# A change to a kernel

A Trainium2 kernel in Tile. Each change is traced through the code before it is run; then its result is given, and at the end why.

## The inputs

From the reference program:

~~~python
D_MODEL = 1024
BATCH = 1
SEQ = 1024
DEPTH = 1
GRID_W = 64
CTX_LEN = 256
NA_HEADS = 8
NA_DH = 64
NA_W = NA_HEADS * NA_DH
NA_KH = 8
NA_KW = 16
GDN_HEADS = 4
GDN_DK = 128
GDN_DV = 128
GDN_W = GDN_HEADS * GDN_DV
GDN_QKV_W = 2 * GDN_HEADS * GDN_DK + GDN_W
GDN_CHUNK = 64
CONV_K = 5
ROPE_AXIS_DIM = GDN_DK // 2
ROPE_BASE = 10000.0
EPS = 1e-6
MIX_W = NA_W + GDN_W
IN_WIDTHS = (NA_W, NA_W, NA_W, NA_W, GDN_QKV_W, GDN_W, 2 * GDN_HEADS, 2 * GDN_HEADS)
IN_DIM = sum(IN_WIDTHS)
IN_SPLITS = tuple(int(s) for s in np.cumsum(IN_WIDTHS)[:-1])
kernel_name = 'hybrid_natten_gdn_diffusion_block'
_drawn_inputs = setup_inputs
def setup_inputs(seed: int = 0) -> dict:
    key = jax.random.key(seed)
    ks = jax.random.split(key, 16)
    f32 = jnp.float32
    nrm = lambda kk, shape, s: jax.random.normal(kk, shape, f32) * s
    x = nrm(ks[0], (BATCH, SEQ, D_MODEL), 1.0)
    c = nrm(ks[1], (BATCH, D_MODEL), 1.0)
    ctx = nrm(ks[2], (BATCH, CTX_LEN, D_MODEL), 1.0)
    c_ctx = nrm(ks[3], (D_MODEL,), 1.0)
    w_ada = nrm(ks[4], (DEPTH, D_MODEL, 3 * D_MODEL), 0.5 * D_MODEL ** -0.5)
    b_ada = nrm(ks[5], (DEPTH, 3 * D_MODEL), 0.01)
    g_pre = 1.0 + nrm(ks[6], (DEPTH, D_MODEL), 0.02)
    g_post = 1.0 + nrm(ks[7], (DEPTH, D_MODEL), 0.02)
    w_in = nrm(ks[8], (DEPTH, D_MODEL, IN_DIM), D_MODEL ** -0.5)
    conv_w = nrm(ks[9], (DEPTH, CONV_K, GDN_QKV_W), CONV_K ** -0.5)
    rpb = nrm(ks[10], (DEPTH, NA_HEADS, 2 * NA_KH - 1, 2 * NA_KW - 1), 0.1)
    A_log = jnp.log(jax.random.uniform(ks[11], (DEPTH, 2, GDN_HEADS), f32, 1.0, 16.0))
    dt = jnp.exp(jax.random.uniform(ks[12], (DEPTH, 2, GDN_HEADS), f32,
                                    math.log(1e-3), math.log(1e-1)))
    dt_bias = dt + jnp.log(-jnp.expm1(-dt))
    gdn_norm_w = 1.0 + nrm(ks[13], (DEPTH, GDN_DV), 0.02)
    w_out = nrm(ks[14], (DEPTH, MIX_W, D_MODEL), MIX_W ** -0.5)
    return {'x': x, 'c': c, 'ctx': ctx, 'c_ctx': c_ctx, 'w_ada': w_ada, 'b_ada': b_ada,
            'g_pre': g_pre, 'g_post': g_post, 'w_in': w_in, 'conv_w': conv_w, 'rpb': rpb,
            'A_log': A_log, 'dt_bias': dt_bias, 'gdn_norm_w': gdn_norm_w, 'w_out': w_out}
def setup_inputs(seed=0):
    import zlib
    import numpy as np
    out = dict(_drawn_inputs(seed))
    spreads = {}
    factors = {'b_ada': 4.821, 'g_pre': 6.551, 'g_post': 8.0, 'rpb': 8.0, 'gdn_norm_w': 8.0}
    for name, (base, spread) in spreads.items():
        noise = np.random.default_rng([zlib.crc32(name.encode()), seed]).standard_normal(out[name].shape)
        drawn = base * np.exp(spread * noise) if base else spread * noise
        out[name] = jnp.asarray(drawn.astype(out[name].dtype))
    for name, factor in factors.items():
        out[name] = (out[name] * factor).astype(out[name].dtype)
    return out
~~~

## The kernel

This version passes the check below. Parts that the changes do not touch are left out, as marked.

~~~python
import math
from contextlib import ExitStack
import ml_dtypes
import numpy as np
import concourse.bass as bass
import concourse.tile as tile
from concourse import mybir
from concourse._compat import with_exitstack
F32 = mybir.dt.float32
F32R = mybir.dt.float32r
I32 = mybir.dt.int32
AF = mybir.ActivationFunctionType
ALU = mybir.AluOpType
AX = mybir.AxisListType
PSUM = bass.MemoryType.PSUM
DRAM = bass.MemoryType.DRAM
P = 128
D = 1024
S = 1024
CT = 256
KC = 8
EPS = 1e-6
NEG = -1.0e30
NCOLS = (24, 32, 32, 24)
KCOL0 = (0, 8, 24, 40)
GCOL0 = (8, 0, 0, 0)
CTYPE = (0, 1, 1, 2)
GW = 497
RPB_FRONT = 136
RPB_LEN = 136 + 3720 + 136
SKEW = RPB_LEN + 240
# ... lines 32 to 70 left out
MOFF = {}
# ... lines 72 to 76 left out
MTOT = _o
W_PARTS = ([((1288, 248), (4096, 16)), ((0, P), (512, P)), ((1024, 264),)]
           + [((c, P),) for c in [1536] + [P * j + o for j in range(1, 4) for o in (0, 512, 1536)]
              + [2048 + P * j for j in range(12)] + [3584 + P * j for j in range(4)]])
W_OFF = {}
# ... lines 82 to 85 left out
def by_partition(w):
    return w.reshape(KC, P, -1).transpose(1, 0, 2)
# ... lines 88 to 111 left out
def bc(ap, shape):
    return ap.to_broadcast(shape)
MERGES = "0l 0t 1l 0z 0u 1t 0w 2l 0e 1z 1u 2t 1w 3l 1e 2z 2u 3t 2w 2e 3z 3u 3w 3e"
W_ORDER = [0, 3, 1, 2, 4, 5, 6, 7]
class K:
    def __init__(self, tc, I, out, dbg=None):
        self.tc, self.nc, self.I, self.out = tc, tc.nc, I, out
        self.dbg = dbg or {}
        self.na_first = None
        self.gm = {}
        self.gate = self.last_pe = self.last_hh = None
        self.seq = False
    def order(self, r, before):
        self.tc.add_manual_dep(r.ins, before, mybir.DependencyInfo(mybir.DependencyClass.NoSync,
                               mybir.DependencyReason.DATA), reason="order on a queue")
    def mm(self, *a, **k):
        r = self.nc.tensor.matmul(*a, **k)
        if self.seq:
            self.pe(r)
    def load(self, dst, src, gate=None):
        r = self.nc.sync.dma_start(dst, src)
        self.last_load = r.ins.name
        gate = gate or self.gate
        if gate:
            self.order(r, gate)
    def dump(self, name, ap):
        if name in self.dbg:
            self.nc.sync.dma_start(self.dbg[name], ap)
    def rsqrt(self, pool, x, n, tag, eps):
        y = pool.tile([P, n], F32, name=f"rq_y_{tag}", tag=f"rq_y{n}")
        self.nc.gpsimd.tensor_scalar(y, x, eps, None, ALU.add)
        self.nc.gpsimd.tensor_tensor(y, y, bc(self.mhalf, [P, n]), ALU.pow)
        return y
    def setup(self, ctx):
        tc, nc, I = self.tc, self.nc, self.I
        self.cp = ctx.enter_context(tc.tile_pool(name="cp", bufs=1, side="left"))
        self.dp = ctx.enter_context(tc.tile_pool(name="dp", bufs=1, space=DRAM))
        cp = self.cp
        c128 = cp.tile([P, 3 * P + 2], F32, name="c128")
# ... lines 151 to 155 left out
        self.cols = cp.tile([P, 117], F32, name="cols")
        self.gg_dram = self.dp.tile([1, D], F32, name="gg_dram")
        self.nwh = cp.tile([P, 1], F32, name="nwh")
        self.ones = cp.tile([P, 1], F32, name="ones")
        nc.gpsimd.memset(self.ones, 1.0)
        self.mhalf = cp.tile([P, 1], F32, name="mhalf")
        nc.gpsimd.memset(self.mhalf, -0.5)
    def phase0(self):
        tc, nc, I = self.tc, self.nc, self.I
        cp = self.cp
        self.hh = self.hp.tile([P, KC, S], F32R, name="hh")
        self.hl = self.hp.tile([P, KC, S], F32R, name="hl")
        self.chh = self.hp.tile([P, KC, CT], F32R, name="chh")
        self.chl = self.hp.tile([P, KC, CT], F32R, name="chl")
        np_, vp, ps = self.np, self.vp, self.ps
        self.v_dram = self.dp.tile([4, 64, 4, 512], F32, name="v_dram")
        self.gates = np_.tile([P, 10, 16], F32, name="gates")
        self.vcx = np_.tile([P, 2, 512], F32, name="vcx")
        with tc.tile_pool(name="p0", bufs=1, side="right", reuse_waits="tile") as p0:
            vt = p0.tile([P, P], F32, name="vt")
            nc.sync.dma_start(vt[:117], I["vecs"])
            pv = ps.tile([P, 512], F32, name="pv", tag="ta", bufs=3)
# ... lines 178 to 181 left out
            th = p0.tile([P, 16], F32, name="th")
            sc = self.sc = self.np.tile([P, 8, 32], F32, name="sc")
# ... lines 184 to 188 left out
            ss = p0.tile([P, 4], F32, name="ss")
            raw = p0.tile([P, KC, 512], F32, name="raw")
            xt = {}
            g0, g1 = [2, 3, 4, 5], [6, 7, 8, 9]
            def chain(dst, src):
                self.load(dst, src)
                self.gate = self.last_load
            def load_x(t):
                x = p0.tile([P, D], F32, name=f"x{t}", tag="x", bufs=4)
                chain(x, I["x"][(t - 2) * P:(t - 1) * P, :])
                sq = p0.tile([P, D], F32, name=f"sq{t}", tag="sq", bufs=1)
                nc.scalar.activation(sq, x, AF.Square, accum_out=ss[:, t - 2:t - 1])
                xt[t] = x
            def norms(ts, rb, ss):
                n = len(ts)
                r = self.rsqrt(p0, ss, n, f"x{ts[0]}", D * EPS)
                rr = p0.tile([P, D], F32, name=f"rr{ts[0]}", tag="sq", bufs=1).rearrange("p (a b) -> p a b", b=P)
                nc.vector.tensor_scalar(rr[:, :n, :], bc(r[:, :n].unsqueeze(2), [P, n, P]), float(D) ** 0.5, None, ALU.mult)
                pt = ps.tile([P, 512], F32, name=f"prr{ts[0]}", tag="tb", bufs=2)
                for i in range(n):
                    nc.tensor.transpose(pt[:, i * P:(i + 1) * P], rr[:, i, :], self.ident)
                nc.scalar.copy(rb, pt[:, :n * P])
            def turn(t, k):
                tag, bufs = (("ta", 3), ("pj", 3))[k > 0]
                pt = ps.tile([P, 4, P], F32, name=f"pt{t}_{k}", tag=tag, bufs=bufs)
                for i in range(4):
                    nc.tensor.transpose(pt[:, i, :], xt[t][:, (k + i) * P:(k + i + 1) * P], self.ident)
                return pt
            def modulate(rw, hi, lo, k, w, rb, alt=True):
                m = hi.shape[-1]
                a, b = am[:, k, w:w + 1], ab[k // 2][:, 0, k % 2, w:w + 1]
                nc.vector.scalar_tensor_tensor(rw, rw, a, rb[:, :m], ALU.mult, ALU.mult)
                if k % 2 and alt:
                    nc.scalar.activation(rw, rw, AF.Identity, bias=b)
                    nc.scalar.copy(hi, rw)
                    nc.gpsimd.tensor_tensor(lo, rw, hi.bitcast(F32), ALU.subtract)
                else:
                    self.last_hh = nc.scalar.activation(hi, rw, AF.Identity, bias=b).ins.name
                    nc.vector.scalar_tensor_tensor(lo, rw, b, hi.bitcast(F32), ALU.add, ALU.subtract)
# ... lines 228 to 231 left out
            rbt = lambda nm: p0.tile([P, 512], F32, name=f"rb{nm}", tag="rb", bufs=2)
            rb = rbt("a")
            am = p0.tile([P, 8, 2], F32, name="am")
            ab = []
            wt = {c: p0.tile([P, KC, 2 * P], F32R, name=f"wqk_{c}") for c in "hl"}
            wv = ([], [])
            wqk = [tuple([w[:, k, P * i:P * i + P] for k in range(KC)] for w in wt.values()) for i in range(2)]
            at = lambda nm, tag, b: ps.tile([P, 512], F32, name=nm, tag=tag, bufs=b)
            pvs = {t: at(f"pv{t}_1", "pj" if t < 5 else "ta", 3) for t in g0}
            pqk = [at(f"p{c}0_0", "ta", 3) for c in "qk"]
            def ada(q):
                par = at(f"par{q}", "tb", 2)
                for k2 in range(0, KC, 2):
                    wa = p0.tile([P, 2, 2, 256], F32, name=f"wada{q}{k2}", tag="wada", bufs=7)
# ... lines 246 to 259 left out
                rows = p0.tile([P, 512], F32, name=f"rows{q}", tag="rows", bufs=1)
# ... lines 261 to 267 left out
                abh = p0.tile([P, 2, 2, 2], F32, name=f"ab{q}")
# ... lines 269 to 276 left out
            def products(q):
                ks = range(2 * q, 2 * q + 2)
                for t in g0:
                    self.mm_tok(pvs[t][:, :264], wv, 0, 264, self.nat_tok(t - 2), ks)
                    if t % 2:
                        yield
                for i in range(2):
                    self.mm_qk(pqk[i], wqk[i], i, 0, ks)
            def load_rows(src, nm, ss, tag, bufs):
                for i in range(src.shape[0] // P):
                    x = p0.tile([P, D], F32, name=f"xr{nm}{i}", tag=tag, bufs=bufs)
                    chain(x, src[i * P:i * P + P, :])
                    self.order(nc.scalar.activation(x, x, AF.Square, accum_out=ss[:, i:i + 1]), self.last_hh)
            def load_t(src, nm, tag, bufs, kk):
                r = []
                for k in range(0, KC, kk):
                    w = p0.tile([P, kk, D // kk], F32, name=f"xt{nm}{k}", tag=tag, bufs=bufs)
                    chain(w, src[:, k:k + kk, :])
                    r.extend(w[:, j, :] for j in range(kk))
                return r
            def gate_w(c0):
                w = [p0.tile([P, KC, P], F32, name=f"wg{c0}{c}", tag="wada", bufs=7).bitcast(F32R) for c in "hl"]
                for k in (0, 4):
                    self.load_w(self.wp, c0, P, f"gz{c0}{k}", load=chain, ks=range(k, k + 4), dst=[v[:, k:k + 4, :] for v in w])
                return [[v[:, k, :] for k in range(KC)] for v in w]
# ... lines 302 to 310 left out
            ss1, ssc = (p0.tile([P, n], F32, name=f"ss{n}_") for n in (4, 2))
# ... lines 312 to 352 left out
        self.g_dram = self.dp.tile([P, SKEW], F32, name="g_dram")
# ... lines 354 to 358 left out
    def res_gate(self, cv, ps, q):
        nc, I = self.nc, self.I
        n = 256 * q
        st = lambda nm: self.wp.tile([P, 512], F32, name=nm, tag="st", bufs=4)
        par = ps.tile([P, 512], F32, name=f"parg{q}", tag="ta", bufs=3)[:, :256]
# ... lines 364 to 372 left out
        rows = cv.tile([P, 256], F32, name=f"growg{q}", tag="grow", bufs=1)
# ... lines 374 to 378 left out
        pg = ps.tile([P, 512], F32, name=f"pg{q}", tag="ta", bufs=3)
# ... lines 380 to 383 left out
    def load_w(self, pool, c0, n, tag, bufs=(3, 4, 4), halves=2, load=None, ks=None, dst=None):
# ... lines 385 to 387 left out
        for k0 in [ks[0]] if ks else range(0, KC, kk):
            wt = lambda c, dt, nb: pool.tile([P, 528], dt, name=f"w{c}_{tag}_{k0}", tag=f"w{c}", bufs=nb)[
# ... lines 390 to 403 left out
    def mm_chan(self, ps, w, hh, hl, t0, n, perm=False, ks=range(KC)):
        nc = self.nc
        his, los = w
        for k in ks:
            wh, wl = his[k], los[k]
            xh, xl = hh[:, k, t0:t0 + n], hl[:, k, t0:t0 + n]
            if perm:
                xh, xl = (v.rearrange("p (a t c) -> p t a c", a=8, t=4) for v in (xh, xl))
            self.mm(ps, wh, xh, start=(k == 0), stop=False)
            self.mm(ps, wh, xl, start=False, stop=False)
            self.mm(ps, wl, xh, start=False, stop=(k == KC - 1))
    def mm_tok(self, ps, w, c0, n, xsel, ks=range(KC)):
        nc = self.nc
        his, los = w
        for k in ks:
            wh, wl = his[k][:, c0:c0 + n], los[k][:, c0:c0 + n]
            xh, xl = xsel(k)
            self.mm(ps, xh, wh, start=(k == 0), stop=False)
            self.mm(ps, xl, wh, start=False, stop=False)
            self.mm(ps, xh, wl, start=False, stop=(k == KC - 1))
    def nat_tok(self, t):
        return lambda k: (self.hh[:, k, t * P:(t + 1) * P], self.hl[:, k, t * P:(t + 1) * P])
    def ctx_tok(self, t):
        return lambda k: (self.chh[:, k, t * P:(t + 1) * P], self.chl[:, k, t * P:(t + 1) * P])
    def values(self, pool, w, n, tiles):
        for t in tiles:
            sel = self.nat_tok(t - 2) if t >= 2 else self.ctx_tok(t)
            pv = self.ps.tile([P, 512], F32, name=f"pv{t}_{n}", tag="pj", bufs=3)
            self.mm_tok(pv[:, :264], w, 0, 264, sel)
            self.values_out(t, n, pv)
    def values_out(self, t, n, pv):
        nc = self.nc
        m = 264 if n == 0 else 248
        if t >= 2:
            vt = self.wp.tile([P, 512], F32, name=f"vt{t}_{n}", tag="st", bufs=4)
# ... lines 439 to 446 left out
    def mm_qk(self, ps, w, i, gr, ks=range(KC)):
        if gr == 2:
            self.mm_chan(ps[:, :CT], w, self.chh, self.chl, 0, CT, ks=ks)
        elif i:
            self.mm_chan(ps, w, self.hh, self.hl, 512 * gr, 512, ks=ks)
        else:
            self.mm_chan(ps.rearrange("p (t a c) -> p t a c", t=4, a=8), w, self.hh, self.hl, 512 * gr, 512, perm=True,
                         ks=ks)
    def qk_out(self, p, i, gr, src):
# ... lines 456 to 458 left out
        hi, lo = (self.wp.tile([P, 512], F32R, name=f"s{c}_{'qk'[i]}{p}{gr}", tag="st", bufs=4)[:, :n] for c in "hl")
# ... lines 460 to 467 left out
    def na_proj(self, ap, ps, pairs):
        for p in pairs:
            for i in range(2):
                w = self.load_w(self.wp, 512 * i + P * p, P, f"n{'qk'[i]}{p}")
                for gr in (2, 0, 1)[1 - i:]:
                    pq = ps.tile([P, 512], F32, name=f"p{'qk'[i]}{p}_{gr}", tag="pj", bufs=3)
                    self.mm_qk(pq, w, i, gr)
                    self.qk_out(p, i, gr, pq)
                    yield
            yield from self.gate_proj(ap, ps, p, 1536 + P * p)
    def gate_proj(self, ap, ps, j, c0, w=None):
        nc = self.nc
        w = w or self.load_w(self.wp, c0, P, f"gz{j}")
        for gr in range(2):
            pz = ps.tile([P, 512], F32, name=f"pz{j}_{gr}", tag="pj", bufs=3)
            self.mm_chan(pz, w, self.hh, self.hl, 512 * gr, 512)
            z = self.wp.tile([P, 512], F32, name=f"st_z{j}{gr}", tag="st", bufs=4)
            nc.scalar.activation(z, pz, AF.Tanh, scale=0.5)
            nc.vector.scalar_tensor_tensor(z, z, 1.0, pz, ALU.add, ALU.mult)
            nc.sync.dma_start(self.z_dram[P * j:P * j + P, 512 * gr:512 * gr + 512], z)
            yield
    def na_load(self, na, p):
# ... lines 490 to 493 left out
        for hh in range(2):
            r0 = P * p + 64 * hh
            kk = na.tile([P, S + CT], F32, name=f"kk{p}_{hh}", tag=f"kk{hh}")
# ... lines 497 to 499 left out
            for i, c in enumerate("hl"):
                q = na.tile([P, S], F32, name=f"q{c}{p}_{hh}", tag=f"q{c}{hh}")
# ... lines 502 to 507 left out
        for hh in range(2):
            gt = na.tile([P, GW], F32, name=f"gt{p}_{hh}", tag=f"gt{hh}")
# ... lines 510 to 512 left out
        vv = na.tile([P, 2 * S], F32, name=f"vv{p}", tag="vv").rearrange("p (t n d) -> p t n d", t=4, n=4)
# ... lines 514 to 518 left out
    def pe(self, r):
        if self.last_pe:
            self.order(r, self.last_pe)
        self.last_pe = r.ins.name
    def na_attn(self, na, ps):
        nc = self.nc
        def load(p):
            qk, gts, vv = self.na_pairs.pop(p) if p in self.na_pairs else self.na_load(na, p)
            self.na_first = self.na_first or self.last_load
            self.na_last = self.last_load
            return qk, gts, vv
        def load_z(p, rt):
            zs[p, rt] = na.tile([P, 512], F32, name=f"zs{p}_{rt}", tag=f"zs{rt}", bufs=1)
            self.load(zs[p, rt], self.z_dram[P * p:P * p + P, 512 * rt:512 * rt + 512])
        self.gms, self.gmi = [self.nw.tile([P, 640], F32, name=f"gm{i}") for i in range(3)], 0
# ... lines 534 to 541 left out
        def values(j):
            p, rt, ct = units[j]
            if ct == 0:
                po[p, rt] = ps.tile([P, 4, P], F32, name=f"po{p}_{rt}", tag="po", bufs=1)
# ... lines 546 to 549 left out
            rs = self.nw.tile([P, 8], F32, name=f"rs{p}_{rt}", tag="rs", bufs=2)
            nc.vector.tensor_scalar(rs, sums[p, rt].rearrange("p a b -> p (a b)"), 2.0, None, ALU.mult)
            nc.vector.reciprocal(rs, rs)
            rb[j] = self.nw.tile([P, 640], F32, name=f"rb{p}_{rt}", tag="pt", bufs=3)[:, :512].rearrange(
                "p (a b) -> p a b", a=8)
            nc.gpsimd.tensor_copy(rb[j], bc(rs.unsqueeze(2), [P, 8, 64]))
        def end(j):
            p, rt, _ = units[j]
            pt = ps.tile([P, 512], F32, name=f"prt{p}_{rt}", tag="po", bufs=1)
# ... lines 559 to 569 left out
            if p == 2:
                self.clock += 4
                w = [self.pf.tile([P, n], F32, name=f"early_{t}", tag=t)[:, :D]
# ... lines 573 to 578 left out
        for i in range(2 * len(units) + 3):
            if i < 2 * len(units):
                j, hh = divmod(i, 2)
                p, rt, ct = units[j]
                if (ct, hh) == (0, 0):
                    sums[p, rt] = self.nw.tile([P, 4, 2], F32, name=f"sums{p}_{rt}", tag="sums", bufs=2)
# ... lines 585 to 598 left out
    def split_w(self, k, hi, lo):
        self.wo[k] = (hi.bitcast(F32R), lo.bitcast(F32R))
        self.split_later(self.I["w_out"][k * P:(k + 1) * P, :], hi, lo)
    def split_later(self, src, hi, lo):
        self.pieces.extend((src[:, o:o + 512], hi[:, o:o + 512], lo[:, o:o + 512]) for o in (0, 512))
        self.load_pieces()
    def load_pieces(self):
        while self.pieces and len(self.staged) < 2:
            src, hi, lo = self.pieces.pop(0)
            self.nraw += 1
            raw = self.g3.tile([P, 512], F32, name=f"raw{self.nraw}", tag="wor", bufs=2)
            self.load(raw, src, self.na_last)
            self.staged.append((self.clock, raw, hi, lo))
    def split_piece(self, n=1, wait=0):
        nc = self.nc
        self.clock += 1
        for _ in range(n):
            if not self.staged or self.clock - self.staged[0][0] < wait:
                return
            _, raw, hi, lo = self.staged.pop(0)
            self.order(nc.scalar.copy(hi.bitcast(F32R), raw), self.last_exp)
            nc.gpsimd.tensor_tensor(lo.bitcast(F32R), raw, hi, ALU.subtract)
            self.load_pieces()
    def split_m(self, k, z, o=0):
        nc = self.nc
        if k not in self.ms:
            if k == 3:
                w = self.g3.tile([P, 18, P], F32, name=f"m{k}", tag="kq", bufs=2).rearrange("p t c -> p (t c)")
                w = w[:, :D], w[:, D:2 * D]
            else:
                w = [self.g3.tile([P, 10, P], F32, name=f"m{c}{k}", tag="kt", bufs=2).rearrange("p t c -> p (t c)")[:, :D]
# ... lines 630 to 634 left out
    def na_scores(self, ps, p, rt, ct, hh, pair, sums):
# ... lines 636 to 650 left out
        sc = ps.tile([P, 1024], F32, name=f"sc{p}_{u}_{hh}", tag="sc", bufs=1)
# ... lines 652 to 659 left out
        nm = self.nw.tile([P, 1], F32, name=f"nm{p}_{u}_{hh}", tag="nm", bufs=4)
        pt = self.nw.tile([P, 640], F32, name=f"pt{p}_{u}_{hh}", tag="pt", bufs=3)
# ... lines 662 to 665 left out
    def na_turn(self, ps, nm, m, pt):
        nc = self.nc
        pc = ps.tile([P, 256], F32, name=f"tc{nm}", tag="tc", bufs=1)
        pl = ps.tile([P, 384], F32, name=f"tr{nm}", tag="tr", bufs=1)
        for cc in range(2):
            self.pe(nc.tensor.transpose(pc[:, cc * P:(cc + 1) * P], pt[:, 384 + cc * P:384 + (cc + 1) * P], self.ident))
        tcx = self.nw.tile([P, 2, P], F32, name=f"tcx{nm}", tag="tcx", bufs=3)
# ... lines 673 to 676 left out
        tl = self.nw.tile([P, 384], F32, name=f"tl{nm}", tag="tl", bufs=3)
        nc.scalar.copy(tl[:m, :], pl[:m, :])
        return tl, tcx
    def na_values(self, p, rt, ct, vv, turned, po):
        nc = self.nc
        m = 4 * NCOLS[ct]
        for cc in range(2):
            for hh in (1, 0):
                hb = 64 * hh
                self.pe(nc.tensor.matmul(po[hb:hb + 64, ct, :], self.vcx[:, cc, P * p + hb:P * p + hb + 64],
                                         turned[hh][1][:, cc, :], start=(cc == 0), stop=False, tile_position=(0, hb)))
        for rc in range(3):
            for hh in (1, 0):
                hb = 64 * hh
                self.pe(nc.tensor.matmul(po[hb:hb + 64, ct, :], vv[:m, ct, rt + rc, hb:hb + 64],
                                         turned[hh][0][:m, rc * P:(rc + 1) * P],
                                         start=False, stop=(rc == 2), tile_position=(0, hb)))
    def phase2(self):
        tc, nc, I = self.tc, self.nc, self.I
        ps = self.ps
        with tc.tile_pool(name="cv", bufs=1, side="right", reuse_waits="tile") as cv:
            self.yd = {}
            rope = cv.tile([P, 1536], F32, name="rope")
            nc.sync.dma_start(rope, I["rope"])
            self.ssq = self.cp.tile([P, 4, 8], F32, name="ssq")
            self.fill, self.ready = self.projections(cv), []
            kq, conv, toks = {}, {}, {}
            def step(h, c):
                if c in "QKV":
                    i = "QKV".index(c)
                    conv[c] = self.conv(cv, ps, 4 * i + h, f"{'qkv'[i]}{h}", i > 0)
                elif c == "p":
                    next(self.fill)
                elif c == "G":
                    self.gate_prep(cv, ps)
                elif c == "F":
                    self.delta_front(cv, ps, h, kq[h])
                elif c == "R":
                    self.res_gate(cv, ps, h)
                elif c == "T":
                    toks[h] = self.qk_tok(cv, ps, h, conv["Q"], conv["K"], rope)
                elif c == "B":
                    kq[h] = self.qk_back(cv, ps, h, toks[h])
                else:
                    for t0 in (0, 2, 6):
                        n = 2 if t0 == 0 else 4
                        pt = ps.tile([P, 4, P], F32, name=f"vtp{h}_{t0}", tag="tb", bufs=2)
                        for t in range(t0, t0 + n):
                            nc.tensor.transpose(pt[:, t - t0, :], conv["V"][:, self.col(t):self.col(t) + P], self.ident)
                        vs = self.wp.tile([P, 512], F32, name=f"vs{h}_{t0}", tag="st", bufs=4).rearrange("p (t c) -> p t c", t=4)
                        nc.scalar.activation(vs[:, :n, :], pt[:, :n, :], AF.Copy, scale=0.5)
                        nc.sync.dma_start(self.vt_dram[h][:, t0:t0 + n, :], vs[:, :n, :])
            blocks = iter(())
            for h in range(4):
                for c in "QK":
                    step(h, c)
                    next(blocks, None)
                for _ in blocks:
                    pass
                step(h - 1, "F") if h else step(h, "G")
                if h > 1:
                    blocks = self.inv_groups((h - 2,), lambda nm, n: cv.tile([P, n], F32, name=nm, tag=nm[:2]))
                for c in "RVppTppUB":
                    step(h, c)
                    next(blocks, None)
            step(3, "F")
            for _ in blocks:
                pass
    def projections(self, pool):
        for h in range(1, 4):
            yield from self.gate_proj(pool, self.ps, 4 + h, 3584 + P * h)
        yield from self.na_proj(pool, self.ps, [1])
        w = self.load_w(self.wp, [(1024, 264)], 264, "nv0", halves=4)
        for t in range(2, 12, 2):
            self.values(pool, w, 0, [t % 10, t % 10 + 1])
            yield
        self.ready.append(True)
        yield from self.na_proj(pool, self.ps, [2, 3])
    def conv(self, cv, ps, chunk, tag, has_ctx):
        nc = self.nc
        w = self.load_w(self.wp, 2048 + P * chunk, P, f"g{tag}")
        xp = cv.tile([P, 1286], F32, name=f"xp_{tag}", tag="xp", bufs=2)
        acc = cv.tile([P, 1282], F32, name=f"acc_{tag}", tag="acc", bufs=3)
        s0 = 0 if has_ctx else 258
        if has_ctx:
            nc.gpsimd.memset(xp[:, 0:2], 0.0)
        nc.gpsimd.memset(xp[:, 258:260], 0.0)
        nc.gpsimd.memset(xp[:, 1284:1286], 0.0)
        if has_ctx:
            pc = ps.tile([P, 512], F32, name=f"gpc_{tag}", tag="pj", bufs=3)
            self.mm_chan(pc[:, :CT], w, self.chh, self.chl, 0, CT)
            nc.scalar.copy(xp[:, 2:258], pc[:, :CT])
        for gr in range(2):
            pl = ps.tile([P, 512], F32, name=f"gpl_{tag}{gr}", tag="pj", bufs=3)
            self.mm_chan(pl, w, self.hh, self.hl, 512 * gr, 512)
            nc.scalar.copy(xp[:, 260 + 512 * gr:772 + 512 * gr], pl)
        wc = lambda tap: self.cols[:, 48 + 12 * tap + chunk:49 + 12 * tap + chunk]
        av = acc[:, s0:]
        nc.scalar.activation(av, xp[:, s0 + 2:1284], AF.Copy, scale=wc(2))
        for tap in (0, 1, 3, 4):
            nc.vector.scalar_tensor_tensor(av, xp[:, s0 + tap:s0 + tap + 1282 - s0], wc(tap), av, ALU.mult, ALU.add)
        nc.scalar.activation(xp[:, s0:1282], av, AF.Tanh, scale=0.5)
        nc.vector.scalar_tensor_tensor(av, xp[:, s0:1282], 1.0, av, ALU.add, ALU.mult)
        return acc
    @staticmethod
    def col(t):
        return t * P if t < 2 else t * P + 2
    def qk_tok(self, cv, ps, h, qa, ka, rope):
        nc, col = self.nc, self.col
        toks = []
        for which, acc in ((1, qa), (0, ka)):
            groups = ((2, 4), (6, 4)) if which else ((0, 2), (2, 4), (6, 4))
            first, m = groups[0][0], 10 - 2 * which
            ss = self.ssq[:, h, :] if which else cv.tile([P, m], F32, name=f"ss{h}", tag="ss", bufs=2)
            pts = []
            for t0, n in groups:
                pt = ps.tile([P, 4, P], F32, name=f"tp{h}_{which}_{t0}", tag="ta", bufs=3)
                for t in range(t0, t0 + n):
                    nc.tensor.transpose(pt[:, t - t0, :], acc[:, col(t):col(t) + P], self.ident)
                tok = cv.tile([P, 4, P], F32, name=f"tok{h}_{which}_{t0}", tag="tok", bufs=6)
                if which:
                    nc.scalar.copy(tok, pt)
                for t in range(n):
                    sq = cv.tile([P, P], F32, name=f"sq{h}_{which}{t0 + t}", tag="sq", bufs=1)
# ... lines 801 to 804 left out
            for t0, n, pt, tok in pts:
# ... lines 806 to 808 left out
                if t0:
                    rot = cv.tile([P, 4, P], F32, name=f"rot{h}_{which}{t0}", tag="sr", bufs=2)
# ... lines 811 to 820 left out
    def qk_back(self, cv, ps, h, toks):
        nc = self.nc
        kq = cv.tile([P, 18, P], F32, name=f"kq{h}", tag="kq", bufs=1)
        for which, t0, n, tok in toks[2:] + toks[:2]:
            pb = ps.tile([P, 4, P], F32, name=f"tb{h}_{which}_{t0}", tag="tb", bufs=2)
# ... lines 826 to 833 left out
    def gate_prep(self, vp, ps):
        tc, nc, I = self.tc, self.nc, self.I
        gt = self.gates
        T = lambda nm, pool=vp: pool.tile([P, 4, 2, 10], F32, name=nm)
        cp = self.cp
        gv = lambda lo: gt[:, :, lo:lo + 8].rearrange("p t (d h) -> p h d t", d=2)
        sm = vp.tile([P, 2, 4, 2], F32, name="sm")
# ... lines 841 to 865 left out
        ea = vp.tile([P, 4, 2], F32, name="ea")
        nc.scalar.activation(ea, sm[:, 0], AF.Exp)
        nc.vector.scalar_tensor_tensor(v8(g), v8(y), -1.0, b8(ea), ALU.mult, ALU.mult)
        pg = ps.tile([P, 512], F32, name="pgc", tag="ta", bufs=3)
# ... lines 870 to 882 left out
        pgt = ps.tile([P, 512], F32, name="pgt", tag="ta", bufs=3)
        nc.tensor.transpose(pgt[:80, :P], fl(gc), self.ident)
        gct = vp.tile([P, P], F32, name="gct", tag="sq")[:80]
        nc.vector.tensor_copy(gct, pgt[:80, :P])
        self.gc_dram = self.dp.tile([80, P], F32, name="gc_dram")
        nc.sync.dma_start(self.gc_dram, gct)
    def delta_front(self, g3, ps, h, kq):
        nc = self.nc
        gcd = self.gc_dram[:, :]
        for t0 in range(0, 10, 2):
            em = g3.tile([P, 2, 2, P], F32, name=f"em{h}_{t0}", tag="em", bufs=5)
# ... lines 894 to 900 left out
            pk = ps.tile([P, 2, 2, P], F32, name=f"pk{h}_{t0}", tag="ta", bufs=3)
# ... lines 902 to 907 left out
            pm = g3.tile([P, 2, 2, P], F32, name=f"pm{h}_{t0}", tag="pm", bufs=2)
            qe = g3.tile([P, 2, 2, P], F32, name=f"qe{h}_{t0}", tag="qe", bufs=2) if t0 else None
# ... lines 910 to 924 left out
    def inv_load(self, g, ab):
        nc = self.nc
        n = min(120, 320 - 120 * g)
        nc.sync.dma_start(ab[:n], self.ab_dram[120 * g:120 * g + n])
        ab = ab[:n].rearrange("p (a b) -> p a b", a=32)
        return ab
    def inv_groups(self, gs, tile):
        abs_ = [self.inv_load(g, tile(f"ab{g}", S)) for g in gs]
        vbs = [tile(f"vb{g}", S) for g in gs]
        tb = tile(f"tb{gs[0]}", 256 * len(gs))
        yield
        yield from self.inv_blocks(gs, abs_, vbs, [tb[:, 256 * i:256 * i + 256] for i in range(len(gs))])
    def inv_blocks(self, gs, abs_, vbs, tbs):
# ... lines 938 to 955 left out
        for g, vb in zip(gs, vbs):
            self.yd[g] = self.dp.tile([vb.shape[0], 32, 32], F32, name=f"yd{g}")
            nc.sync.dma_start(self.yd[g], vb)
    def inv_merge(self, g3, ps, h):
        nc = self.nc
        pm = []
        for d in range(2):
            pool, tag = (g3, f"pm{d}") if h % 2 else (self.pf, f"kk{d}")
            pm.append(pool.tile([P, 10, P], F32, name=f"pmf{h}_{d}", tag=tag))
            nc.sync.dma_start(pm[d][0:96], self.pm_dram[h][0:96, d])
        if h == 0:
            self.vls = [self.pf.tile([P, S], F32, name=f"vl{i}", tag=f"q{c}") for i, c in enumerate(("l0", "h1"))]
            self.tms = [g3.tile([P, 10, P], F32, name=f"tm{i}") for i in range(3)]
            self.xo = g3.tile([P, 10, 64], F32, name="xo")
# ... lines 970 to 975 left out
        vd, ld = (g3.tile([P, 2, 10, 32], F32, name=f"{c}d{h}", tag=f"{c}d", bufs=2) for c in "vl")
# ... lines 977 to 979 left out
        vx = self.pf.tile([P, S], F32, name=f"vx{h}", tag="ql1")
# ... lines 981 to 989 left out
        zt = g3.tile([P, 2, 10, 32], F32, name=f"zt{h}", tag="zt", bufs=1)
        for d in range(2):
            pz = ps.tile([P, 10, 32], F32, name=f"tz{h}_{d}", tag="ta", bufs=3)
# ... lines 993 to 1006 left out
        for d in range(2):
            pu = ps.tile([P, 10, 32], F32, name=f"tu{h}_{d}", tag="tb", bufs=2)
# ... lines 1009 to 1020 left out
        z2 = g3.tile([P, 2, 10, 64], F32, name=f"z2{h}", tag="z2", bufs=1)
        A, B = slice(0, 64), slice(64, 128)
        parts = [(d, t0, 5) for d in range(2) for t0 in (0, 5)]
        for d, t0, n in parts:
            pz = ps.tile([P, 8, 64], F32, name=f"tz2{h}_{d}{t0}", tag="ta", bufs=3)
# ... lines 1026 to 1030 left out
        for t0 in (0, 5):
            pus = [ps.tile([P, 8, 64], F32, name=f"tu2{h}_{d}{t0}", tag="tb", bufs=2) for d in range(2)]
# ... lines 1033 to 1042 left out
    def delta_load(self, g3, h):
        nc = self.nc
        tl = lambda nm, n, b: g3.tile([P, n, P], F32, name=f"{nm}{h}", tag=nm, bufs=b)
# ... lines 1046 to 1053 left out
        if h == 0:
            self.rho = self.rsqrt(self.cp, self.ssq.rearrange("p h t -> p (h t)"), 32, "rho", 4 * EPS)
            self.rho2 = self.cp.tile([P, 32], F32, name="rho2")
            nc.gpsimd.tensor_tensor(self.rho2, self.rho, self.rho, ALU.mult)
        return kq, v, kt_, *(w.rearrange("p (d t) c -> p d t c", d=2) for w in (tm, qe))
    def delta_scan(self, g3, ps):
# ... lines 1060 to 1063 left out
        for h in range(4):
            ops, st, seen = nxt, [None, None], set()
            o = g3.tile([P, 8, P], F32, name=f"o{h}", tag="o", bufs=2)
            self.ovar = g3.tile([P, 8], F32, name=f"ovar{h}", tag="ovar", bufs=2)
            chain = [ps.tile([P, 512], F32, name=f"pa{h}_{d}", tag=f"pa{d}", bufs=1)[:, :P] for d in range(2)]
            for i in range(10):
                if i == 3 and h < 3:
                    nxt = self.delta_load(g3, h + 1)
                if (h, i) == (3, 1):
                    w = [g3.tile([P, n, P], F32, name=f"early_{t}", tag=t, bufs=2).rearrange("p t c -> p (t c)")
# ... lines 1074 to 1082 left out
    def delta_step(self, g3, ps, h, i, ts, ops, st, chain, o, seen, ends):
# ... lines 1084 to 1089 left out
        for d, t, pa in dirs:
            if i < 9:
                kd.append(g3.tile([P, P], F32, name=f"kd{nm[d]}", tag="kdt", bufs=3))
# ... lines 1093 to 1096 left out
            if d:
                vb = g3.tile([P, P], F32, name=f"vb{nm[d]}", tag="vbt", bufs=2)
# ... lines 1099 to 1101 left out
            if i:
                self.pe(nc.tensor.matmul(pa, kq[:, t, :], st[d], start=True, stop=True))
                y.append(g3.tile([P, P], F32, name=f"y{nm[d]}", tag="yt", bufs=2))
# ... lines 1105 to 1107 left out
        def by_queries():
            for (d, t, pa), s in zip(dirs, old):
                self.pe(nc.tensor.matmul(po[:, d, 0, :], kq[:, t + 8, :], s, start=True, stop=True))
# ... lines 1111 to 1115 left out
        if i == 2:
            next(ends, None)
            po = self.po = ps.tile([P, 2, 2, P], F32, name=f"pos{h}", tag="os", bufs=1)
        for d, t, pa in dirs:
            self.pe(nc.tensor.matmul(pa, tm[:, d, t, :], y[d], start=True, stop=True))
            vn.append(g3.tile([P, P], F32, name=f"vn{nm[d]}", tag="vnt", bufs=4))
# ... lines 1122 to 1128 left out
        if i < 9:
            for d, t, pa in dirs:
                self.pe(nc.tensor.matmul(pa, kd[d], vn[d], start=True, stop=True))
                sn = g3.tile([P, P], F32, name=f"s{nm[d]}", tag=f"st{d}", bufs=3)
# ... lines 1133 to 1153 left out
    def squares(self, g3, h, o, ts):
        for t in ts:
            sq = g3.tile([P, P], F32, name=f"osq{h}_{t}", tag="osq", bufs=1)
            self.nc.scalar.activation(sq, o[:, t, :], AF.Square, accum_out=self.ovar[:, t:t + 1])
    def delta_end(self, g3, ps, h, o):
        nc = self.nc
        zg = g3.tile([P, S], F32, name=f"zg{h}", tag="zg", bufs=1)
# ... lines 1161 to 1169 left out
        for gr in range(2):
# ... lines 1171 to 1173 left out
            pt = ps.tile([P, 4, P], F32, name=f"ot{h}_{gr}", tag="os", bufs=1)
# ... lines 1175 to 1187 left out
    def phase4(self, p4, ps, last):
        nc, I = self.nc, self.I
        g3 = self.g3
        tl = lambda c, k: p4.tile([P, D], F32, name=f"{c}{k}")
        gt = lambda tag, n: g3.tile([P, n, P], F32, name=f"fin{tag}", tag=tag, bufs=2).rearrange("p t c -> p (t c)")
# ... lines 1193 to 1195 left out
        raws = self.pf.tile([P, 2 * S], F32, name="mr", tag="vv")
        raws = [raws[:, :D], raws[:, D:]] + [p4.tile([P, D], F32, name=f"mr{i}") for i in range(2)]
# ... lines 1198 to 1204 left out
        def split_in():
            for i, k in enumerate(ms):
                raw = raws[i % 4]
                mh, ml = (tl(c, k).bitcast(F32R) for c in ("mh", "ml"))
                self.order(nc.scalar.copy(mh, raw), self.last_exp)
                nc.vector.tensor_tensor(ml, raw, mh.bitcast(F32), ALU.subtract)
                self.ms[k] = (mh, ml)
                if i + 4 < len(ms):
                    load_m(i + 4)
                yield
        tags = ["sc", "sc", "tc", "tr", "po", "pa0", "pa1", "os"]
        xs = []
        def products(py, t, n, ks):
            tt, nn = slice(t * P, (t + 1) * P), slice(512 * n, 512 * n + 512)
            for k in ks:
                (mh, ml), (wh, wl) = self.ms[k], self.wo[k]
                nc.tensor.matmul(py, mh[:, tt], wh[:, nn], start=(k == W_ORDER[0]), stop=False)
                nc.tensor.matmul(py, ml[:, tt], wh[:, nn], start=False, stop=False)
                nc.tensor.matmul(py, mh[:, tt], wl[:, nn], start=False, stop=(k == W_ORDER[-1]))
        for tg in range(0, 8, 4):
            tns = [(t, n) for t in range(tg, tg + 4) for n in range(2)]
            pys = {}
            def new(tn, tag):
                t, n = tn
                if tag != "sc":
                    pys[tn] = ps.tile([P, 512], F32, name=f"py{t}_{n}", tag=tag, bufs=1)
                elif n == 0:
                    w = ps.tile([P, 1024], F32, name=f"py{t}", tag=tag, bufs=1)
                    pys[t, 0], pys[t, 1] = w[:, :512], w[:, 512:]
            rest = W_ORDER
            if tg == 0:
# ... lines 1236 to 1241 left out
                for i, k in enumerate(W_ORDER[:6]):
# ... lines 1243 to 1247 left out
                    if i == 3:
                        self.split_w(7, g3.tile([P, 8, P], F32, name="wh7", tag="o", bufs=2).rearrange(
# ... lines 1250 to 1253 left out
                ggb = g3.tile([P, D], F32, name="ggb", tag="zg", bufs=1)
                gd = self.gg_dram[:, :]
                nc.sync.dma_start(ggb, bass.AP(gd.tensor, gd.offset, [[0, P], [1, D]]))
                products(pys[tns[7]], *tns[7], W_ORDER[:6])
                for tn in tns:
                    products(pys[tn], *tn, [W_ORDER[6]])
                rest = W_ORDER[7:]
                w = g3.tile([P, 16, P], F32, name="finx", tag="qe", bufs=1).rearrange("p t c -> p (t c)")
                xs = [(w[:, D * i:D * i + D], gt("v", 10)[:, :D]) for i in range(2)]
            else:
                for tn, tag in zip(tns, tags):
                    new(tn, tag)
            for tn in tns:
                products(pys[tn], *tn, rest)
                t, n = tn
                if n:
                    self.out_tile(p4, t, [pys[t, n] for n in range(2)], ggb,
                                  *xs[t % 2])
    def out_tile(self, p4, t, py, ggb, x, y):
        nc, I = self.nc, self.I
        nc.sync.dma_start(x, I["x"][t * P:(t + 1) * P, :])
        ss = p4.tile([P, 2], F32, name=f"yss{t}", tag="yss", bufs=2)
        for n in range(2):
            nn = slice(512 * n, 512 * n + 512)
            nc.scalar.activation(y[:, nn], py[n], AF.Square, accum_out=ss[:, n:n + 1])
            nc.vector.tensor_tensor(y[:, nn], py[n], ggb[:, nn], ALU.mult)
        v = p4.tile([P, 1], F32, name=f"yv{t}", tag="yv", bufs=2)
        nc.vector.tensor_tensor(v, ss[:, 0:1], ss[:, 1:2], ALU.add)
        r = self.rsqrt(p4, v, 1, f"y{t}", D * EPS)
        for n in range(2):
            nn = slice(512 * n, 512 * n + 512)
            nc.vector.scalar_tensor_tensor(y[:, nn], y[:, nn], r, x[:, nn], ALU.mult, ALU.add)
            nc.sync.dma_start(self.out[t * P:(t + 1) * P, nn], y[:, nn])
    def phase_a2(self):
        tc, ps = self.tc, self.ps
        with tc.tile_pool(name="a2", bufs=1, side="right", reuse_waits="tile") as ap:
            ready = self.ready
            buf = lambda nm, tag, n: self.pf.tile([P, n], F32, name=f"{nm}_{tag}", tag=tag)
            def blocks():
                vv = buf("ab", "vv", 2 * S)
                yield from self.inv_groups((2,), lambda nm, n: buf("tb2", "qh0", n) if n < S else vv[:, :S] if "ab" in nm
                                           else vv[:, S:])
                self.mk = self.pf.tile([P, MTOT], mybir.dt.bfloat16, name="mk")
                self.load(self.mk, self.I["masks"])
                while len(ready) < 4:
                    yield
                self.na_pairs = {0: self.na_load(None, 0)}
                yield
            def merges():
                heads = [self.inv_merge(ap, ps, h) for h in range(4)]
                for c in MERGES.split():
                    h = int(c[0])
                    while c[1:] == "l" and (8 * h + 7) // 12 not in self.yd:
                        yield
                    next(heads[h])
                    if c[1:] == "e":
                        ready.append(h)
                    yield
            pr, gens = self.fill, (blocks(), merges())
            credit = [0.0, 0.0]
            first = True
            for _ in range(3):
                next(pr)
            for _ in pr:
                for i, (g, r) in enumerate(zip(gens, (3, 3))):
                    credit[i] += r
                    while credit[i] > 0:
                        if i:
                            with tc.high_priority(offset=200):
                                next(g, None)
                        elif first:
                            first = False
                            with tc.high_priority(offset=300):
                                next(g, None)
                        else:
                            next(g, None)
                        credit[i] -= 1
            for g in gens:
                for _ in g:
                    pass
    def phase_b(self):
        tc = self.tc
        g3 = self.g3
        self.wo, self.ms, self.pieces, self.staged, self.clock, self.nraw = {}, {}, [], [], 0, 0
        self.last_pe = None
        with tc.tile_pool(name="bs", bufs=1, space=PSUM, reuse_waits="tile") as ps:
            sc = self.delta_scan(g3, ps)
            with tc.tile_pool(name="nw", bufs=1, side="left", reuse_waits="tile") as self.nw, \
                 tc.tile_pool(name="na", bufs=1, side="right", reuse_waits="tile") as na:
                done = 0
                for i, _ in enumerate(self.na_attn(na, ps)):
                    while done < min(118, 1 + max(0, i - 2) * 117 // 127):
                        next(sc)
                        done += 1
            with tc.tile_pool(name="p4", bufs=1, side="right", reuse_waits="tile") as p4:
                self.phase4(p4, ps, sc)
    def run(self):
        tc = self.tc
        with ExitStack() as ctx:
            self.setup(ctx)
            dt = lambda nm, shape: self.dp.tile(shape, F32, name=nm)
            self.kq_dram = [dt(f"kq_dram{h}", [P, 18, P]) for h in range(4)]
            self.pm_dram = [dt(f"pm_dram{h}", [P, 2, 10, P]) for h in range(4)]
            self.kt_dram = [dt(f"kt_dram{h}", [P, 10, P]) for h in range(4)]
            self.vt_dram = [dt(f"vt_dram{h}", [P, 10, P]) for h in range(4)]
            self.tm_dram = [dt(f"tm_dram{h}", [P, 2, 10, P]) for h in range(4)]
            self.qe_dram = [dt(f"qe_dram{h}", [P, 2, 8, P]) for h in range(4)]
            self.qk_dram = self.dp.tile([2, 512, S + S + CT], F32, name="qk_dram")
            self.ab_dram = dt("ab_dram", [320, 1024])
            self.z_dram = dt("z_dram", [D, S])
            self.m_dram = dt("m_dram", [D, S])
            with tc.tile_pool(name="np", bufs=1, side="right", reuse_waits="tile") as self.np, ExitStack() as fx:
                with tc.tile_pool(name="wp", bufs=1, side="left", reuse_waits="tile") as self.wp, \
                     tc.tile_pool(name="hp", bufs=1, side="left", reuse_waits="tile") as self.hp, \
                     tc.tile_pool(name="as", bufs=1, space=PSUM, reuse_waits="tile") as self.ps:
                    with tc.tile_pool(name="vp", bufs=1, side="right", reuse_waits="tile") as self.vp:
                        self.phase0()
                    self.phase2()
                    self.pf = fx.enter_context(tc.tile_pool(name="pf", bufs=1, side="right", reuse_waits="tile"))
                    self.phase_a2()
                with tc.tile_pool(name="g3", bufs=1, side="left", reuse_waits="tile") as self.g3:
                    self.phase_b()
@with_exitstack
def hybrid_kernel(ctx, tc, I, out, dbg=None):
    K(tc, I, out, dbg).run()
def kernel(**inputs):
    import concourse.bacc as bacc
    from concourse.bass_utils import run_bass_kernel_spmd
    nc = bacc.Bacc("TRN2", target_bir_lowering=False, num_devices=1)
    arrays = layout_inputs(inputs)
    I = {k: nc.dram_tensor(f"in_{k}", v.shape, mybir.dt.from_np(v.dtype), kind="ExternalInput").ap()
         for k, v in arrays.items()}
    out = nc.dram_tensor("out_y", (S, D), F32, kind="ExternalOutput").ap()
    with tile.TileContext(nc, schedule_with_timeline_sim=True) as tc:
        hybrid_kernel(tc, I, out)
    r = run_bass_kernel_spmd(nc, [{f"in_{k}": v for k, v in arrays.items()}], core_ids=[0])
    return r.results[0]["out_y"].reshape(1, S, D)
~~~

## The check

Each version is built for the chip and then run in the instruction-level simulator with its race detector on. The run must end, and the outputs must be finite and agree with the reference within bounds. A version can fail by a data race, a semaphore race, a deadlock, NaN or inf, wrong values, a read of memory that it has not written, or a refusal by the build. The simulator fills memory that was never written with NaN and refuses most reads of bytes that still belong to an earlier tile. Tile gives a tile its slot at its first write; tiles of one tag take their slots in the order in which the code first writes them, while other ready work may be reordered; a deadlock over slots is found when the kernel is built.

## Change 1, to the kernel above

~~~diff
--- before.py
+++ after.py
@@ -736,7 +736,7 @@
                 step(h - 1, "F") if h else step(h, "G")
                 if h > 1:
                     blocks = self.inv_groups((h - 2,), lambda nm, n: cv.tile([P, n], F32, name=nm, tag=nm[:2]))
-                for c in "RVppTppUB":
+                for c in "RppTVppUB":
                     step(h, c)
                     next(blocks, None)
             step(3, "F")
~~~

### Trace

1. The single hunk, in `phase2`, changes the step string from "RVppTppUB" to "RppTVppUB". The two branches that concern V are `c in "QKV"`, which runs `conv`, and "U", the `else` branch that transposes `conv["V"]`. V moves from position 2 to position 5, after two `next(self.fill)` calls and T. Touched:
- SBUF tags "acc" (bufs=3) and "xp" (bufs=2) in `cv`.
- The `load_w` tags in `wp`.
- PSUM tags "pj" (bufs=3) and "ta" (bufs=3).
- The `conv` dict.
- The pairing of steps with `next(blocks, None)`.

No shape, index or engine changes.

2. Python-level data. T reads `conv["Q"], conv["K"]`, both set in `for c in "QK"` before the string. U reads `conv["V"]` at position 8, and V sets it at position 5 of the same head. Each name is written for the right `h` before its read. The string keeps nine letters and four "p", so the count of `next` calls is unchanged.

3. Tag "acc", 3 slots. First writes still run Q0, K0, V0, Q1, K1, V1 up to V3.
- Q0, K0 and V0 take three free slots.
- Q1 needs a release. Q0 and K0 are read by the transposes of `acc[:, col(t):col(t) + P]` in T0, and V0 by U0, all earlier in the code than Q1.
- At h=3, V3 finds Q3 and K3 already read by T3.

Moving V after T lowers the number of live tiles at V's first write, so this tag has more room than before.

4. Tag "xp", 2 slots. Each `xp` ends at `scalar_tensor_tensor(av, xp[:, s0:1282], 1.0, av, ...)` inside its own `conv`. For V (`has_ctx` true) the memsets cover 0:2, 258:260 and 1284:1286, and the copies cover 2:258, 260:772 and 772:1284. All 1286 columns are written before the taps read them.

5. Question: does a weight tile held by the suspended `fill` generator across a `yield` starve V's `load_w`, whose signature has `bufs=(3, 4, 4)`? The yields of `projections`, numbered:
- 1–6: `gate_proj` for three heads, two yields per load.
- 7–8: `na_proj` pair 1, q, with `(2, 0, 1)[1:]` giving two groups.
- 9–11: k, three groups.
- 12–13: the gate.
- 14–18: `values` with "nv0", halves=4.

The sixteen "p" of `phase2` reach yield 16.

6. Old position of V: after yields 0, 4, 8 and 12. New position: after yields 2, 6, 10 and 14.
- h=0, after 2: gz5 has had both `mm_chan` calls traced, so nothing has a later reader.
- h=1, after 6: gz7 is finished in the same way.
- h=2, after 10: nk1 still has group 1 to run at yield 11. One 128-column weight is live beside V's. The old order had one 128-column weight live at Q3, K3 and V3, where gz1 was held after yield 12.
- h=3, after 14: "nv0", 264 columns over 8 k-chunks, is live until yield 18, which falls in `phase_a2`.

7. Slots held by "nv0". The tile is `[P, 528]` per `k0`, and 528 = 2 × 264, which fits `kk` = 2 with halves=4. That gives four `k0` trips, each with tiles tagged `w{c}` by `tag=f"w{c}", bufs=nb`. The hi and lo parts must persist, because `mm_tok` reads `his[k]` and `los[k]` for all k on every token tile. Four tiles per tag therefore fill the two tags of bufs=4. A 128-column load at halves=2 takes two tiles per tag (4 × 128 = 512 ≤ 528), so step 6's h=2 case needs 2 + 2 = 4 and fits. The lines of `load_w` that set `kk` and pair tags with bufs are left out; this count rests on the printed shape, tag and defaults.

8. In the old order, did any `load_w` fall inside the life of "nv0"? V3 came before yield 13, and T, U, B and `delta_front` print no load. In `phase_a2`, `next(pr)` three times finishes yields 17 and 18 before the next load. None did. The new order places `load_w(..., "gv3")` after yield 14, needing two more tiles per tag: 4 + 2 = 6 against 4.

9. Is the shortage a cycle, given that ready work may be reordered? "nv0" is released only after `values` for yields 15–18, eight `pv` tiles tagged "pj". In code order the first writes on "pj" run pv2, pv3, then gpc_v3, gpl_v30, gpl_v31, then pv4, pv5 and onward. Tiles of one tag are first written in code order, so pv4 follows gpc_v3. The matmuls into gpc_v3 read the gv3 weights, which need a free hi/lo slot. That slot frees only when the last `pv` matmuls have read "nv0". The chain gv3 → nv0 release → pv4 → gpc_v3 → gv3 closes on itself on every schedule.

10. Remaining places. T's "ta" tiles are allocated and read within `qk_tok`, and `conv` uses only "pj". The "tok" tiles live from T to B, and V does not touch that tag. The `blocks` generator uses the tags ab, vb and tb in `cv`, which the move leaves alone. Pool sizes are unchanged, since the same tiles are allocated.

11. Weighing: heads 0 to 2 close, and data order holds throughout. At h=3 the weight slots and the "pj" order form a cycle, which the build should find as a deadlock before any simulation. The remaining doubt is the tile count inside `load_w`. The forecast is a deadlock.

Verdict before the run: it deadlocks (chance of passing: 7 in 100).

### Result

The version deadlocked.

~~~text
DeadlockException: Deadlock detected!
Tile wh_gv3_0_3749 (needed by I-3752, InstTensorCopy from kernel.py::396) is waiting for a slot of tag 'wh' of pool 'wp' (bufs=4); all of that tag's slots are held by wh_nv0_0_3566, wh_nv0_2_3572, wh_nv0_4_3578, wh_nv0_6_3584.
Tile wr_nq2_4_4300 (needed by I-4303, InstDMACopy from kernel.py::394) is waiting for a slot of tag 'wr' of pool 'wp' (bufs=3); all of that tag's slots are held by wr_gv3_0_3748, wr_gv3_4_3754, wr_nq2_0_4294.
If the tiles on a line above must be live at the same time, raise bufs= for their tag or give some of them another tag.
  line 1387, in kernel: with tile.TileContext(nc, schedule_with_timeline_sim=True) as tc:
~~~

## Trying a fix

Steps 8 and 9 found this fault. The message's first line confirms the count: wh_nv0_0, _2, _4 and _6 hold all four "wh" slots while wh_gv3_0 waits. On its second line, wr_nq2_4 waits behind the unconverted wr_gv3_0 and wr_gv3_4.

~~~diff
--- before.py
+++ after.py
@@ -737,5 +737,5 @@
                 if h > 1:
                     blocks = self.inv_groups((h - 2,), lambda nm, n: cv.tile([P, n], F32, name=nm, tag=nm[:2]))
-                for c in "RppTVppUB":
+                for c in ("RppTVppUB" if h < 3 else "RpTVpppUB"):
                     step(h, c)
                     next(blocks, None)
~~~

At head 3, V now follows yield 13, where gz1 is finished and "nv0" is not loaded until yield 14. Both weight sets are thus used in turn, with V still after T. Heads 0 to 2 keep the changed order, four "p" and nine letters remain, and no tile grows. The remaining risk is a later slot shortage or race hidden by the first deadlock; it looks small. Chance of passing: 89 in 100.

The patched version passed the check.

The pass confirms that V3 placed before the load of "nv0" meets no deadlock and no check error; it names no closing link, and the patched version was not run on a chip. The patch cures the fault by code order alone: at head 3 no tile of "nv0" is loaded before the weights of V3. It gives up part of the change at head 3: T and V each run one `next(self.fill)` earlier. More `bufs` in `load_w` is another place, at the cost of space in `wp`; it was not tried.

## Why change 1 failed

The rule comes from Tile's slot order: a slot frees only after its tile's last reader, and tiles of one tag are first written in code order. A load may therefore not need slots held by tiles whose remaining readers sit behind it on another tag. Before the change, every `conv` load of `phase2` was traced before "nv0" was loaded, so no `conv` load had to wait for "nv0" to give up a weight slot.

On a chip. The build stops while the instructions are being ordered, so no program exists and nothing reaches a chip.

The trace in hindsight. Steps 8 and 9 decided the case and hold: 4 + 2 = 6 tiles against 4 slots, and remaining readers of "nv0" that come later in the code than V3.

Step 7 rested on left-out lines of `load_w` and inferred its counts from `[P, 528]` and `halves=4`. The message settles the hi count of "nv0" and `bufs=4` on that tag. It does not name the "pj" link of step 9, which rests on the printed code order. The pass of the patched version showed no second fault behind the first.

To carry over. When steps are reordered around a suspended generator, number its yields and list the tiles it still holds at each moved step. Add the moved step's tiles of the same tag, compare with `bufs`, and check whether the held tiles' remaining readers sit behind the moved step, on another shared tag or through data.
